# A change to a kernel

A Trainium2 kernel in Tile for eight cores. Each change is traced through the code before it is run; then its result is given, and at the end why.

## The inputs

From the reference program:

~~~python
D_MODEL = 1024
BATCH = 1
SEQ = 512
DEPTH = 1
ATT_HEADS = 8
ATT_HEAD_DIM = 128
KV_LATENT = 256
IDX_HEADS = 8
IDX_DIM = 64
TOPK_MAX = 256
Q_BLOCK = 128
ATT_SCALE = ATT_HEAD_DIM ** -0.5
INDEX_SCALE = (IDX_HEADS ** -0.5) * (IDX_DIM ** -0.5)
DN_HEADS = 8
DN_DK = 128
DN_DV = 128
CONV_WIDTH = 4
CHUNK = 64
N_GROUPS = 4
EXPERTS_PER_GROUP = 8
N_EXPERTS = N_GROUPS * EXPERTS_PER_GROUP
EXPERT_TOPK = 2
EXPERT_FF = 512
MOE_BLOCK = 128
LN_EPS = 1e-5
RMS_EPS = 1e-6
ATT_Q_COLS = ATT_HEADS * ATT_HEAD_DIM
IDX_Q_COLS = IDX_HEADS * IDX_DIM
DN_QK_COLS = DN_HEADS * DN_DK
DN_V_COLS = DN_HEADS * DN_DV
CONV_CH = 2 * DN_QK_COLS + DN_V_COLS
COL_SIZES = (ATT_Q_COLS, KV_LATENT, IDX_Q_COLS, IDX_DIM, IDX_HEADS,
             CONV_CH, DN_HEADS, DN_HEADS, DN_V_COLS, 2 * D_MODEL)
N_IN = sum(COL_SIZES)
SPLITS = tuple(int(v) for v in np.cumsum(COL_SIZES)[:-1])
kernel_name = 'hybrid_dsa_gated_deltanet_hier_moe'
_drawn_inputs = setup_float32
def setup_float32(seed: int = 0) -> dict:
    key = jax.random.key(0)
    ks = jax.random.split(key, 24)
    f32 = jnp.float32
    L, D = DEPTH, D_MODEL
    beta = (8.0 * DEPTH) ** -0.25
    def nrm(k, shape, scale):
        return jax.random.normal(k, shape, f32) * scale
    dt = jnp.exp(jax.random.uniform(ks[10], (L, DN_HEADS), f32, math.log(1e-3), math.log(1e-1)))
    return {
        'x': nrm(ks[0], (BATCH, SEQ, D), 1.0),
        'c': nrm(ks[1], (BATCH, D), 1.0),
        'w_ada': nrm(ks[2], (L, D, 6 * D), 0.1 * D ** -0.5),
        'b_ada': nrm(ks[3], (L, 6 * D), 0.01),
        'w_in': nrm(ks[4], (L, D, N_IN), D ** -0.5),
        'kv_norm_g': 1.0 + nrm(ks[5], (L, KV_LATENT), 0.02),
        'w_uk': nrm(ks[6], (L, ATT_HEADS, KV_LATENT, ATT_HEAD_DIM), KV_LATENT ** -0.5),
        'w_uv': nrm(ks[7], (L, ATT_HEADS, KV_LATENT, ATT_HEAD_DIM), KV_LATENT ** -0.5),
        'conv_w': nrm(ks[8], (L, CONV_WIDTH, CONV_CH), CONV_WIDTH ** -0.5),
        'a_log': jnp.log(jax.random.uniform(ks[9], (L, DN_HEADS), f32, 1.0, 16.0)),
        'dt_bias': dt + jnp.log(-jnp.expm1(-dt)),
        'dn_norm_g': 1.0 + nrm(ks[11], (L, DN_DV), 0.02),
        'w_br_att': nrm(ks[12], (L, ATT_Q_COLS, D), ATT_Q_COLS ** -0.5),
        'w_br_dn': nrm(ks[13], (L, DN_V_COLS, D), DN_V_COLS ** -0.5),
        'w_out': nrm(ks[14], (L, D, D), beta * D ** -0.5),
        'w_route_grp': nrm(ks[15], (L, D, N_GROUPS), D ** -0.5),
        'w_route_exp': nrm(ks[16], (L, D, N_EXPERTS), D ** -0.5),
        'w_gate': nrm(ks[17], (L, N_EXPERTS, D, EXPERT_FF), D ** -0.5),
        'w_up': nrm(ks[18], (L, N_EXPERTS, D, EXPERT_FF), D ** -0.5),
        'w_down': nrm(ks[19], (L, N_EXPERTS, EXPERT_FF, D), beta * EXPERT_FF ** -0.5),
        'ln_g': 1.0 + nrm(ks[20], (L, 2, D), 0.02),
        'ln_b': nrm(ks[21], (L, 2, D), 0.02),
    }
def setup_float32(seed=0):
    import zlib
    import numpy as np
    out = dict(_drawn_inputs(seed))
    spreads = {}
    factors = {'b_ada': 3.471, 'kv_norm_g': 8.0, 'dn_norm_g': 28.463}
    for name, (base, spread) in spreads.items():
        noise = np.random.default_rng([zlib.crc32(name.encode()), seed]).standard_normal(out[name].shape)
        drawn = base * np.exp(spread * noise) if base else spread * noise
        out[name] = jnp.asarray(drawn.astype(out[name].dtype))
    for name, factor in factors.items():
        out[name] = (out[name] * factor).astype(out[name].dtype)
    return out
def setup_inputs():
    return {k: jnp.asarray(v).astype(jnp.bfloat16) for k, v in setup_float32(0).items()}
~~~

## The kernel

This version passes the check below. Parts that the changes do not touch are left out, as marked.

~~~python
# ... lines 1 to 3 stand in the diff
f32 = mybir.dt.float32
bf16 = mybir.dt.bfloat16
f16 = mybir.dt.float16
i32 = mybir.dt.int32
A = mybir.ActivationFunctionType
O = mybir.AluOpType
G8 = [list(range(8))]
NEG = -1e30
ALPHA = 2.0 ** 0.25
LN_EPS = 1e-5
RMS_EPS = 1e-6
ATT_SCALE = 128.0 ** -0.5
IDX_SCALE = (8.0 ** -0.5) * (64.0 ** -0.5)
C_QA, C_KV, C_QI, C_KI, C_WI, C_Q, C_K, C_V, C_A, C_B, C_Z, C_G = (
    0, 1024, 1280, 1792, 1856, 1864, 2888, 3912, 4936, 4944, 4952, 5976)
CAP = 64
# ... lines 20 to 28 left out
def _consts():
# ... lines 30 to 33 left out
    pair = (p[:, None] % 64 == p[None, :] % 64).astype(np.float16)
# ... lines 35 to 40 left out
    iota = np.tile(np.arange(CAP, dtype=np.float16)[None], (128, 1))
# ... lines 42 to 47 left out
def kernel(tc, ins, outs):
    nc = tc.nc
    dbg = getattr(tc, "_dbg", None)
    pid = nc.partition_id()
    V, S, P, T = nc.vector, nc.scalar, nc.gpsimd, nc.tensor
    w_in = ins["w_in"][0]
    K = _consts()
    def kp(ap):
        return ap.rearrange("(k p) f -> p k f", p=128)
    with tc.sbuf_pool(name="sb", bufs=1) as cp, tc.psum_pool(name="ps", bufs=8) as pp:
        def PS(dt=f32):
            return pp.tile([128, 512] if dt == f32 else [128, 1024], dt, tag="ps", name="ps")
        def W(name):
            return cp.tile([128, 4096], bf16, name=name, tag="W", bufs=12)
        def F(name, shape=(128, 512)):
            return cp.tile(list(shape), f32, name=name, tag="F", bufs=7)
        def H(name, shape=(128, 512), dt=f16):
            return cp.tile(list(shape), dt, name=name, tag="H", bufs=18)
        def H2(name, shape, dt=f16):
            return cp.tile(list(shape), dt, name=name, tag="H2", bufs=6)
        def B8(name, shape, dt=f16):
            return cp.tile(list(shape), dt, name=name, tag="B8", bufs=2)
        def B4(name, shape, dt=f16):
            return cp.tile(list(shape), dt, name=name, tag="B4", bufs=3)
        def C(name, shape, dt=f32, **kw):
            return cp.tile(list(shape), dt, name=name, **kw)
        def act(out, in_, func, **kw):
            return S.activation(out, in_, func, **kw)
        def v4(ap):
            return ap.rearrange("p (a b) -> p a b", b=128)
# ... lines 78 to 80 left out
        def LD(out, in_):
            i = nc.sync.dma_start(out=out, in_=in_).ins
            if len(loads) >= 4:
                tc.add_manual_dep(i, loads[-4].name, DEP, reason="few loads in flight")
            loads.append(i)
        rowb = C("rowb", [64, 128], bf16)
        rows = C("rows", [64, 128], bf16)
        V.memset(rowb[:], 0.0)
        V.memset(rows[:], 0.0)
        ident = C("ident", [128, 128], f16)
        identb = C("identb", [128, 128], bf16)
        ccol = C("ccol", [128, 1], bf16)
        nc.scalar.dma_start(out=ident[:], in_=nc.inline_tensor(K["ident"], name="c_ident")[:, :])
# ... lines 94 to 104 left out
        for i in range(4):
            LD(out=x_sb[:, i], in_=x_src[:, i])
        rd = nc.gpsimd.dma_start
        rd(out=sm[:, 0:1], in_=ins["a_log"][0, bass.ds(pid, 1)].partition_broadcast(128))
        rd(out=sm[:, 1:2], in_=ins["dt_bias"][0, bass.ds(pid, 1)].partition_broadcast(128))
        for j in range(3):
            rd(out=rows[6 + 4 * j:10 + 4 * j, :], in_=ins["conv_w"][0][:, bass.ds(pid * 128 + 1024 * j, 128)])
        rd(out=rows[18:20, :], in_=ins["kv_norm_g"][0].rearrange("(k p) -> k p", p=128))
# ... lines 113 to 118 stand in the diff
            for j in range(2):
                k0 = 4 * i + 2 * j
                LD(out=t[:, 2 * j:2 * j + 2], in_=kp(w_in[:, C_QI:C_QI + 584])[:, k0:k0 + 2])
# ... lines 122 to 130 stand in the diff
        def ld_dn(j, c0):
            LD(out=wdn[:, :, 128 * j:128 * j + 128], in_=kp(w_in[:, bass.ds(pid * 128 + c0, 128)]))
        ld_dn(1, C_K)
        wkv = wt0[:, 2048:4096].rearrange("p (k f) -> p k f", k=8)
        LD(out=wkv, in_=kp(w_in[:, C_KV:C_KV + 256]))
        ld_dn(0, C_Q)
        wada2 = W("wada2")
# ... lines 138 to 141 left out
        dmask = C("dmask", [128, 128], bf16)
# ... lines 143 to 146 left out
        nc.gpsimd.dma_start(out=dmask[:], in_=nc.inline_tensor(K["dmask"], name="c_dmask")[:, :])
        wqa = []
# ... lines 149 to 153 left out
        wqa = [wqa[k // 4][:, k % 4] for k in range(8)]
# ... lines 155 to 172 left out
        LD(out=wrt[:, :, 0:4], in_=kp(ins["w_route_grp"][0]))
        LD(out=wrt[:, :, 4:36], in_=kp(ins["w_route_exp"][0]))
# ... lines 175 to 202 left out
        ones16 = C("ones16", [128, 128], f16)
# ... lines 204 to 211 left out
        V.scalar_tensor_tensor(out=tc1[:], in0=tch[:], scalar=1.0, in1=cf[:], op0=O.add, op1=O.mult)
        cond = C("cond", [128, 1], f16)
        V.tensor_scalar(out=cond[:], in0=tc1[:], scalar1=0.5, scalar2=None, op0=O.mult)
        def modpart(w, n, nm):
            mps = PS()
            for m in range(n):
                T.matmul(mps[:, m:m + 1], w[:, 128 * m:128 * m + 128], cond[:, 0:1], start=True, stop=True)
            modm = C("modm" + nm, [128, n])
            V.tensor_copy(modm[:], mps[:, 0:n])
            moda = C("moda" + nm, [128, 8, n])
            with tc.collective(replica_groups=G8, shared_outs=[moda[:]], sems=1, stream="mod" + nm) as cc:
                cc.remote_dma_broadcast_einops(moda[:], modm[:], remote_sem=cc.sems[0], repeat="R p f -> S p R f")
                cc.wait_inc(cc.sems[0], 16, acquire=[moda[:]])
            return moda
# ... lines 226 to 232 left out
        for t in range(4):
# ... lines 234 to 240 left out
            else:
                act(dst, src, A.Copy)
            if t == 1:
                bps = PS(bf16)
                T.transpose(bps[:, 0:64], rowb[:, :], identb[0:64, 0:64])
                bcol = C("bcol", [128, 48])
                V.tensor_copy(bcol[:], bps[:, 0:48])
                for o in (8, 32):
# ... lines 249 to 260 stand in the diff
        def bc(ap, n=64):
            return ap.unsqueeze(2).broadcast_to([128, 8, n])
        def bc4(ap, h, n=64):
            return ap[:, 4 * h:4 * h + 4].unsqueeze(2).broadcast_to([128, 4, n])
        wk32 = F("wk32", (128, 8, 64))
        wkhl = H2("wkhl", [128, 8, 2, 64])
        hof = F("hof", (128, 8, 64))
# ... lines 268 to 273 left out
        V.tensor_tensor(out=wab2[:], in0=wab[:], in1=bc(sc1, 2), op=O.mult)
        V.tensor_tensor(out=shl[:, :, 1], in0=sh1, in1=shl[:, :, 0], op=O.subtract)
# ... lines 276 to 293 left out
        with tc.issue_after(shi):
            smf = C("smf", [128, 2])
            V.tensor_copy(smf[:], sm[:])
            eal = C("eal", [128, 1])
            act(eal[:], smf[:, 0:1], A.Exp)
        av = C("av", [128, 4])
        V.tensor_scalar(out=av[:], in0=ab[:, 0:8:2], scalar1=smf[:, 1:2], scalar2=None, op0=O.add)
        ax = C("ax", [128, 4])
        V.tensor_scalar(out=ax[:], in0=av[:], scalar1=-1.0, scalar2=None, op0=O.mult)
        V.tensor_tensor(out=ax[:], in0=ax[:], in1=av[:], op=O.min)
        ex = C("ex", [128, 4])
# ... lines 305 to 308 left out
        V.tensor_scalar(out=beta[:], in0=tb[:], scalar1=1.0, scalar2=0.5, op0=O.add, op1=O.mult)
# ... lines 310 to 315 left out
        for h in range(2):
            hs = slice(4 * h, 4 * h + 4)
            V.tensor_tensor(out=wk32[:, hs], in0=wA2[h], in1=bc4(sc1, h), op=O.mult)
            act(wkhl[:, hs, 0], wk32[:, hs], A.Copy)
            V.tensor_tensor(out=hlo[:, hs], in0=hof[:, hs], in1=hhi[:, hs], op=O.subtract)
            V.tensor_tensor(out=wkhl[:, hs, 1], in0=wk32[:, hs], in1=wkhl[:, hs, 0], op=O.subtract)
        for k in (0, 2, 3, 4):
# ... lines 323 to 337 stand in the diff
            for hl in (hhi, hlo):
                for g_ in range(2):
                    sl = slice(64 * g_, 64 * g_ + 64)
                    fl = dict(start=k == 0 and hl is hhi, stop=k == 7 and hl is hlo, skip_group_check=True)
                    T.matmul(qtok[sl, 0:256], hl[:, k], wA[k][:, 256 * g_:256 * g_ + 256], **fl)
        kps = PS()
# ... lines 344 to 349 stand in the diff
        kb2 = C("kb2", [64, 2])
        V.tensor_copy(kb2[:], kbp[0:64, 0:2])
        V.tensor_tensor(out=kb[0:64, :], in0=kb2[:, 0:1], in1=kb2[:, 1:2], op=O.add)
        qh = cp.tile([128, 4, 64], f16, name="qh", tag="HH", bufs=16)
        ql_ = cp.tile([128, 4, 64], f16, name="ql_", tag="HH", bufs=16)
        act(qh[:].rearrange("p a b -> p (a b)"), qtok[:, 0:256], A.Copy)
        V.tensor_tensor(out=ql_[:].rearrange("p a b -> p (a b)"), in0=qtok[:, 0:256],
                        in1=qh[:].rearrange("p a b -> p (a b)"), op=O.subtract)
# ... lines 358 to 374 left out
        act(kh[:], kps[:], A.Identity, bias=kb[:, 0:1])
        V.scalar_tensor_tensor(out=kl[:], in0=kps[:], scalar=kb[:, 0:1], in1=kh[:], op0=O.add, op1=O.subtract)
        for g_ in range(2):
            sl = slice(64 * g_, 64 * g_ + 64)
            for k in range(8):
                for hl in (hhi, hlo):
                    T.matmul(wps[sl, 0:4], hl[:, k], wA[k][:, 576 + 4 * g_:580 + 4 * g_],
# ... lines 382 to 431 stand in the diff
        sq = H("sq")
        act(sq[:], kT[:], A.Square)
        wk_ = F("wk_", (128, 256))
        for g_ in range(2):
            sl = slice(64 * g_, 64 * g_ + 64)
            V.tensor_tensor(out=wk_[sl], in0=sps[sl, 256 * g_:256 * g_ + 256], in1=cb[sl, 256 * g_:256 * g_ + 256],
                            op=O.add)
# ... lines 439 to 455 stand in the diff
                T.matmul(gps[:, 128 * n:128 * n + 128], ghl[:, i, n:n + 1].broadcast_to([128, 128]), tri16,
                         start=i == 0, stop=i == 1)
# ... lines 458 to 481 stand in the diff
        V.reciprocal(bkk[:], rs8[:])
# ... lines 483 to 501 stand in the diff
        zg = H("zg", (128, 4, 128))
        def zmm(i):
            ps = PS()
            for n in (0, 1):
                for k in range(8):
                    T.matmul(ps[:, 128 * n:128 * n + 128], hT[:, k, 128 * (2 * i + n):128 * (2 * i + n) + 128],
                             wdn[:, k, 384:512], start=k == 0, stop=k == 7)
            tz = F("tz", (128, 256))
# ... lines 510 to 516 stand in the diff
            return cp.tile([128, 2, 128], f16, name=name, tag="HH", bufs=16)
        def f2(t):
            return t[:].rearrange("p a b -> p (a b)")
        for l in range(7):
            for hf in range(2):
                t = HH(f"bl{l}{hf}")
                eng = V if l < 2 else P
                eng.tensor_tensor(out=t[:], in0=LT[:, 2 * hf:2 * hf + 2],
                                  in1=lvl[:, l].unsqueeze(1).broadcast_to([128, 2, 128]), op=O.mult)
# ... lines 526 to 532 stand in the diff
                        T.transpose(xp[:, 128 * n:128 * n + 128], z[:, n], ident[:])
                    x_ = HH(f"X{hf}")
                    act(f2(x_), xp[:, 0:256], A.Copy)
                    Xc[hf] = x_
        csq = F("csq", (64, 256))
        css = C("css", [64, 1])
        act(csq[:], ckp[0:64, 0:256], A.Square, accum_out=css[:])
        cms = C("cms", [64, 1])
        V.tensor_scalar(out=cms[:], in0=css[:], scalar1=1.0 / 256, scalar2=RMS_EPS, op0=O.mult, op1=O.add)
        crs = C("crs", [64, 1])
# ... lines 543 to 548 stand in the diff
        with tc.collective(replica_groups=G8, shared_outs=[ck[:]], sems=1, stream="ckv") as cc:
            cc.remote_dma_broadcast_einops(ck[:], cko[:], remote_sem=cc.sems[0],
                                           repeat="R (a b) f -> S (R a) b f", sizes={"a": 16, "b": 4})
            cc.wait_inc(cc.sems[0], 16, acquire=[ck[:]])
        with tc.issue_after(lti):
            eGr = H("eGr")
            act(eGr[:], gps[:], A.Exp)
# ... lines 556 to 561 left out
            etl = C("etl", [128, 4])
            act(etl[:], tl[:], A.Exp)
            dgl = C("dgl", [128, 2, 128], f16)
            for n in range(1, 3):
                P.tensor_scalar(out=dgl[:, n - 1], in0=ident[:], scalar1=gl[:, n:n + 1], scalar2=0.0, op0=O.mult,
                                op1=O.add)
            rk = C("rk", [128, 4])
            P.tensor_tensor(out=rk[:], in0=rs8[:], in1=mhalf[:, 0:4], op=O.pow)
            bke = C("bke", [128, 4])
            V.tensor_tensor(out=bke[:], in0=bkk[:], in1=eG[:], op=O.mult)
# ... lines 572 to 587 stand in the diff
            for hh in range(4):
                for c in range(2):
                    o = (hh * 2 + c) * 128
                    T.transpose(ps[:, o:o + 128], wuk[:, 4 * h2 + hh, c], identb[:])
            act(wukT[:, 4 * h2:4 * h2 + 4], ps[:, :], A.Copy)
        gsc = C("gsc", [128, 2])
        V.tensor_scalar(out=gsc[:], in0=col[:, 18:20], scalar1=ATT_SCALE, scalar2=None, op0=O.mult)
        ckT = H2("ckT", [128, 2, 512])
        def mk_ckT():
            ctp = PS(f16)
            for c in range(2):
                for t in range(4):
                    T.transpose(ctp[:, 512 * c + 128 * t:512 * c + 128 * t + 128], ck[:, t, 128 * c:128 * c + 128],
                                ident[:])
            act(ckT[:].rearrange("p a b -> p (a b)"), ctp[:, :], A.Copy)
        def mk_ql(c):
            if c == 0:
                box["ql"] = H2("ql", [128, 2, 512])
            ps = PS()
            for h in range(8):
                T.matmul(ps[:, 64 * h:64 * h + 64], wukT[:, h, c], box["qa"][:, h], start=True, stop=True)
            act(box["ql"][:, c], ps[:], A.Copy, scale=gsc[:, c:c + 1])
        def gate(j, i):
            if j == 0 and i == 0:
                box["gts"] = H2("gts", [128, 8, 2, 64])
            ps = PS()
            for k in range(8):
                T.matmul(ps[:, 0:256], wgt[:, k, 128 * j:128 * j + 128], hT[:, k, 256 * i:256 * i + 256],
                         start=k == 0, stop=k == 7)
            tg = F("tg", (128, 256))
# ... lines 618 to 631 stand in the diff
            tb2 = C("tb2", [64, 128])
            V.tensor_copy(tb2[:], top[64:128, :])
            mn = C("mn", [64, 128])
            V.tensor_tensor(out=mn[:, 0:127], in0=top[0:64, 0:127], in1=tb2[:, 126::-1], op=O.min)
            V.tensor_tensor(out=mn[:, 127:128], in0=top[0:64, 127:128], in1=tb2[:, 127:128], op=O.max)
            thr = C("thr", [128, 1])
            V.reduce_max(thr[0:64, :], mn[:], axis=mybir.AxisListType.X)
            V.tensor_copy(thr[64:128, :], thr[0:64, :])
            def kperm(t):
                return t[:].rearrange("p (a b) -> p b a", b=4)
            bv = bia[:].rearrange("p (b a) -> p b a", b=4)
            V.tensor_scalar(out=bv, in0=kperm(isc), scalar1=thr[:, 0:1], scalar2=NEG, op0=O.is_lt, op1=O.mult)
            V.tensor_tensor(out=bv, in0=bv, in1=kperm(cb), op=O.add)
# ... lines 645 to 647 left out
        def att_s(j):
# ... lines 649 to 666 left out
        def att_p(j):
            pr, dg = at[j]["pr"], at[j]["dg"]
            ptp = PS()
            for b in range(4):
                T.matmul(ptp[:, 128 * b:128 * b + 128], pr[:, 128 * b:128 * b + 128], dg[:], start=True, stop=True)
            pT = H("pT")
            V.tensor_copy(pT[:], ptp[:])
            at[j]["pT"] = pT
        def att_o(j):
# ... lines 676 to 682 left out
            act(olT[:, 0, js], ol[:, 0:128], A.Copy, scale=col[:, 18:19])
            V.tensor_scalar(out=olT[:, 1, js], in0=ol[:, 128:256], scalar1=col[:, 19:20], scalar2=None, op0=O.mult)
        def att_y():
            yps = PS()
            for h in range(8):
                for c in range(2):
# ... lines 689 to 716 stand in the diff
                    T.matmul(p2[:, 0:256], ident[:], f2(Xc[hf]), start=True, stop=False, skip_group_check=True)
                    for n in range(2):
                        T.matmul(p2[:, 128 * n:128 * n + 128], Zc[hf][:, n], Pm[hf][:, n], start=False,
                                 stop=True, skip_group_check=True)
                    xn = HH(f"X{hf}")
# ... lines 722 to 763 stand in the diff
        for hf in range(2):
            for n in range(2):
                m = 2 * hf + n
                ns = slice(128 * m, 128 * m + 128)
                T.matmul(ups[:, ns], Zc[hf][:, n], vti[:, m], start=m == 0, stop=m == 0, skip_group_check=True)
                if m > 0:
                    T.matmul(wtp[:, ns], kti[:, m], Zc[hf][:, n], start=True, stop=True)
# ... lines 771 to 776 left out
        def scan(n):
            ns = slice(128 * n, 128 * n + 128)
            y = cp.tile([128, 128], f16, name="yv", bufs=2)
            S16 = sc["S"]
            if n > 0:
                T.matmul(ups[:, ns], WT[:, n], S16[:], start=False, stop=True, skip_group_check=True)
            act(y[:], ups[:, ns], A.Copy)
            if n > 0:
                T.matmul(ops_[:, ns], qTe[:, ns], S16[:], start=True, stop=False, skip_group_check=True)
            if n < 3:
                sp2 = PS()
                if n > 0:
                    T.matmul(sp2[:, 0:128], dgl[:, n - 1], S16[:], start=True, stop=False)
                T.matmul(sp2[:, 0:128], ktl[:, n], y[:], start=n == 0, stop=True)
                Sn = cp.tile([128, 128], f16, name="S16", bufs=2)
                act(Sn[:], sp2[:, 0:128], A.Copy)
                sc["S"] = Sn
            T.matmul(ops_[:, ns], qkT[:, n], y[:], start=n == 0, stop=True, skip_group_check=True)
        oss = C("oss", [128, 4])
        orr = C("orr", [128, 4])
        on = H("on", (128, 4, 128))
# ... lines 798 to 822 stand in the diff
                                   in1=zg[:, n], op0=O.mult, op1=O.mult)
            T.transpose(otp[:, 128 * n:128 * n + 128], on[:, n], ident[:])
        gh = C("gh", [128, 1])
        V.tensor_scalar(out=gh[:], in0=col[:, 20:21], scalar1=0.5, scalar2=None, op0=O.mult)
        ydn = H("ydn")
        act(ydn[:], otp[:, 0:512], A.Copy, scale=gh[:, 0:1])
        yda = H("yda", (128, 8, 64))
# ... lines 830 to 832 left out
            cc.wait_inc(cc.sems[0], 16, acquire=[yda[:]])
        att_p(2)
# ... lines 835 to 841 stand in the diff
            cc.remote_dma_broadcast_einops(gta[:].rearrange("p r j f -> p r (j f)"),
                                           box["gts"][:].rearrange("p s j f -> p s (j f)"),
# ... lines 844 to 847 left out
        V.tensor_tensor(out=G2[:], in0=col[:, 21:29], in1=s2p, op=O.mult)
        B2 = C("B2", [128, 8])
# ... lines 850 to 865 stand in the diff
            grow.append(gr)
        xa = C("xa", [128, 512])
        P.tensor_scalar(out=xa[:], in0=xts[:], scalar1=ALPHA, scalar2=0.0, op0=O.mult, op1=O.add)
        wr2 = C("wr2", [128, 8, 36], f16)
        V.tensor_tensor(out=wr2[:], in0=wrt[:], in1=bc(G2[:], 36), op=O.mult)
        B2r = H("B2r", (128, 8, 64))
# ... lines 872 to 892 left out
        V.tensor_tensor(out=m2[:], in0=r3(brd), in1=gta[:, :, 1, :], op=O.mult)
        bra = proj64(wbr[1], yat)
        m1 = F("m1", (128, 8, 64))
        V.tensor_tensor(out=m1[:], in0=r3(bra), in1=gta[:, :, 0, :], op=O.mult)
        mg = H("mg", (128, 8, 64))
        V.tensor_tensor(out=mg[:], in0=m1[:], in1=m2[:], op=O.add)
# ... lines 899 to 923 left out
        V.tensor_tensor(out=yg[:], in0=yo[:], in1=grow[0][:], op=O.mult)
# ... lines 925 to 941 left out
        V.tensor_tensor(out=lgt[:], in0=rps[0:64, 0:36], in1=rbias[:], op=O.add)
# ... lines 943 to 945 left out
        V.tensor_scalar(out=goh[:], in0=lgt[:, 0:4], scalar1=gm[:, 0:1], scalar2=NEG, op0=O.is_lt, op1=O.mult)
        ngm = C("ngm", [64, 1])
        V.tensor_scalar(out=ngm[:], in0=gm[:], scalar1=-1.0, scalar2=None, op0=O.mult)
        lem = C("lem", [64, 4, 8])
        V.tensor_tensor(out=lem[:], in0=lgt[:, 4:36].rearrange("p (a b) -> p a b", a=4),
                        in1=goh[:].unsqueeze(2).broadcast_to([64, 4, 8]), op=O.add)
# ... lines 952 to 958 left out
        V.tensor_scalar(out=nt1[:], in0=t8[:, 0:1], scalar1=-1.0, scalar2=None, op0=O.mult)
# ... lines 960 to 964 left out
        V.scalar_tensor_tensor(out=dn2[:], in0=e2[:], scalar=1.0, in1=gsum[:], op0=O.add, op1=O.mult)
# ... lines 966 to 968 left out
        V.tensor_scalar(out=pe2[:], in0=pe[:], scalar1=rdn2[:, 0:1], scalar2=None, op0=O.mult)
        mgate = C("mgate", [64, 32], f16)
        V.scalar_tensor_tensor(out=mgate[:], in0=lef, scalar=t8[:, 1:2], in1=pe2[:], op0=O.is_ge, op1=O.mult)
        allg = C("allg", [128, 4, 32], f16)
        with tc.collective(replica_groups=G8, shared_outs=[allg[:]], sems=1, stream="gate") as cc:
# ... lines 974 to 980 left out
        P.tensor_tensor(out=x1a[:], in0=n16[:], in1=lnf[0][:], op=O.mult)
        P.tensor_tensor(out=x1a[:], in0=x1a[:], in1=lnf[1][:], op=O.add)
# ... lines 983 to 985 left out
        V.tensor_scalar(out=sel[:], in0=gat[:], scalar1=0.0, scalar2=None, op0=O.is_gt)
# ... lines 987 to 996 left out
        V.tensor_tensor(out=pos[:], in0=pps[:, 0:16], in1=self_, op=O.mult)
        pos16 = C("pos16", [128, 16], f16)
        V.tensor_scalar(out=pos16[:], in0=pos[:], scalar1=-1.0, scalar2=None, op0=O.add)
# ... lines 1000 to 1004 left out
        V.tensor_scalar(out=gf[:], in0=gat[:].rearrange("p a b -> p (a b)"), scalar1=0.5, scalar2=None, op0=O.mult)
# ... lines 1006 to 1085 left out
        V.tensor_tensor(out=yg2[:], in0=fps[:], in1=grow[1][:], op=O.mult)
        n2 = F("n2")
        layer_norm(yg2[:], x1a[:], n2[:], "2")
        V.tensor_tensor(out=n2[:], in0=n2[:], in1=lnr[:, 2], op=O.mult)
        x2 = H("x2", dt=bf16)
        V.tensor_tensor(out=x2[:], in0=n2[:], in1=lnr[:, 3], op=O.add)
# ... lines 1092 to 1101 left out
~~~

## The check

Each version is built for the chip and then run in the instruction-level simulator with its race detector on. The run must end, and the outputs must be finite and agree with the reference within bounds. A version can fail by a data race, a semaphore race, a deadlock, NaN or inf, wrong values, a read of memory that it has not written, or a refusal by the build. The simulator fills memory that was never written with NaN and refuses most reads of bytes that still belong to an earlier tile. Tile gives a tile its slot at its first write; tiles of one tag take their slots in the order in which the code first writes them, while other ready work may be reordered; a deadlock over slots is found when the kernel is built.

## Change 1, to the kernel above

~~~diff
--- before.py
+++ after.py
@@ -1,3 +1,4 @@
+from contextlib import nullcontext
 import numpy as np
 import concourse.bass as bass
 from concourse import mybir
@@ -113,6 +114,9 @@
         rd(out=rows[20:21, :], in_=ins["dn_norm_g"][0].rearrange("(k p) -> k p", p=128))
         rd(out=rows[21:29, :], in_=ins["ln_g"][0, 0].rearrange("(k p) -> k p", p=128))
         rd(out=rows[29:37, :], in_=ins["ln_b"][0, 0].rearrange("(k p) -> k p", p=128))
+        wab = C("wab", [128, 8, 2], bf16)
+        for j, c0 in enumerate((C_A, C_B)):
+            LD(out=wab[:, :, j:j + 1], in_=kp(w_in[:, bass.ds(pid + c0, 1)]))
         wA = []
         for i in range(2):
             t = W(f"wA{i}")[:, 0:2336].rearrange("p (k f) -> p k f", k=4)
@@ -122,9 +126,6 @@
             wA.append(t)
         wA2 = [t[:, :, 512:576] for t in wA]
         wA = [wA[k // 4][:, k % 4] for k in range(8)]
-        wab = C("wab", [128, 8, 2], bf16)
-        for j, c0 in enumerate((C_A, C_B)):
-            LD(out=wab[:, :, j:j + 1], in_=kp(w_in[:, bass.ds(pid + c0, 1)]))
         blob = C("blob", [128, 320 + 7 * 128], f16)
         LD(out=blob[:], in_=nc.inline_tensor(K["blob"], name="c_blob")[:, :])
         wdn = W("wdn")[:].rearrange("p (k f) -> p k f", k=8)
@@ -249,12 +250,8 @@
                     V.tensor_scalar(out=bcol[:, o:o + 8], in0=bcol[:, o:o + 8], scalar1=1.0, scalar2=None, op0=O.add)
         xo = H("xo", (128, 8, 64), bf16)
         V.tensor_copy(xo[:], xT[:, :, bass.ds(pid * 64, 64)])
-        cps2 = PS(bf16)
-        T.transpose(cps2[:, 0:64], rows[:, :], identb[0:64, 0:64])
-        col = C("col", [128, 64])
-        V.tensor_copy(col[:], cps2[:, 0:64])
         wrmp = PS()
-        for i in range(8):
+        for i in range(14):
             T.matmul(wrmp[:], ident[:], x_sb[:, i % 4, 0:512], start=True, stop=True)
         mod1 = modsum(moda1, 16, 0, "s1")
         sh1, sc1 = mod1[:, 0:8], mod1[:, 8:16]
@@ -323,15 +320,6 @@
             hTv(k)
         for k in (1, 5, 6):
             hTa(k)
-        cdg = B4("cdg", [128, 12, 128])
-        for i in (4, 5, 6, 7, 0, 1, 2, 3, 8, 9, 10, 11):
-            P.tensor_scalar(out=cdg[:, i], in0=ident[:], scalar1=col[:, 6 + i:7 + i], scalar2=0.0,
-                            op0=O.mult, op1=O.add)
-        tri16 = blob[:, 0:128]
-        pair = C("pair", [128, 128])
-        P.tensor_copy(pair[:], blob[:, 128:256])
-        iota = blob[:, 256:320]
-        lvl = blob[:, 320:1216].rearrange("p (a b) -> p a b", a=7)
         qtok = PS()
         wps = PS()
         for k in range(8):
@@ -344,6 +332,19 @@
         def kmm(a, b):
             for k in range(a, b):
                 T.matmul(kps[:], wkhl[:, k], xT[:, k], start=k == 0, stop=k == 7)
+        cps2 = PS(bf16)
+        T.transpose(cps2[:, 0:64], rows[:, :], identb[0:64, 0:64])
+        col = C("col", [128, 64])
+        V.tensor_copy(col[:], cps2[:, 0:64])
+        cdg = B4("cdg", [128, 12, 128])
+        for i in (4, 5, 6, 7, 0, 1, 2, 3, 8, 9, 10, 11):
+            P.tensor_scalar(out=cdg[:, i], in0=ident[:], scalar1=col[:, 6 + i:7 + i], scalar2=0.0,
+                            op0=O.mult, op1=O.add)
+        tri16 = blob[:, 0:128]
+        pair = C("pair", [128, 128])
+        P.tensor_copy(pair[:], blob[:, 128:256])
+        iota = blob[:, 256:320]
+        lvl = blob[:, 320:1216].rearrange("p (a b) -> p a b", a=7)
         kmm(0, 3)
         kb = C("kb", [128, 1])
         V.memset(kb[:], 0.0)
@@ -382,50 +383,63 @@
                              start=k == 0 and hl is hhi, stop=k == 7 and hl is hlo)
         wix = C("wix", [128, 4])
         V.tensor_scalar(out=wix[:], in0=wps[:, 0:4], scalar1=IDX_SCALE, scalar2=None, op0=O.mult)
+        state = {"r": 0, "pin": None}
         acc = F("acc")
+        box = {}
         def iscore(j):
             ips = PS()
             T.matmul(ips[:], qT2[0][:, j], kh[:], start=True, stop=False)
             T.matmul(ips[:], qT2[1][:, j], kh[:], start=False, stop=False)
             T.matmul(ips[:], qT2[0][:, j], kl[:], start=False, stop=True)
             rl = F("rl")
-            act(rl[:], ips[:], A.Relu)
+            box["rl"] = act(rl[:], ips[:], A.Relu).ins
             if j == 0:
                 V.tensor_scalar(out=acc[:], in0=rl[:], scalar1=wix[:, 0:1], scalar2=None, op0=O.mult)
             else:
                 V.scalar_tensor_tensor(out=acc[:], in0=rl[:], scalar=wix[:, j:j + 1], in1=acc[:],
                                        op0=O.mult, op1=O.add)
-        def dproj(j):
-            ps = PS()
-            for k in range(8):
+        def dproj(j, a=0, b=8):
+            if a == 0:
+                box["p"] = PS()
+            ps = box["p"]
+            for k in range(a, b):
                 T.matmul(ps[:], wdn[:, k, 128 * j:128 * j + 128], hT[:, k], start=k == 0, stop=k == 7)
+            if b < 8:
+                return None
             raw = H("raw", (128, 516))
             P.memset(raw[:, 0:3], 0.0)
             act(raw[:, 3:515], ps[:], A.Copy)
             return raw
-        def dconv(j, raw):
-            ps2 = PS()
-            for i in range(4):
+        def dconv(j, raw, a=0, b=4):
+            if a == 0:
+                box["c"] = PS()
+            ps2 = box["c"]
+            for i in range(a, b):
                 T.matmul(ps2[:], cdg[:, 4 * j + i], raw[:, i:i + 512], start=i == 0, stop=i == 3)
+            if b < 4:
+                return None
             th = F("th")
             act(th[:], ps2[:], A.Tanh, scale=0.5)
             s = H(f"s{j}")
-            V.scalar_tensor_tensor(out=s[:], in0=th[:], scalar=1.0, in1=ps2[:], op0=O.add, op1=O.mult)
+            with (tc.issue_after(state["pin"]) if state["pin"] is not None else nullcontext()):
+                box["s"] = V.scalar_tensor_tensor(out=s[:], in0=th[:], scalar=1.0, in1=ps2[:], op0=O.add,
+                                                  op1=O.mult).ins
             return s
         for j in range(4):
             iscore(j)
         rawk = dproj(1)
-        lnx = C("lnx", [128, 4])
-        act(lnx[:], ex[:], A.Ln, bias=1.0)
-        wrm = C("wrm", [128, 1])
-        act(wrm[:], ex[:, 0:1], A.Exp)
-        sp_ = C("sp_", [128, 4])
-        V.scalar_tensor_tensor(out=sp_[:], in0=av[:], scalar=0.0, in1=lnx[:], op0=O.max, op1=O.add)
-        g = C("g", [128, 4])
-        V.tensor_scalar(out=g[:], in0=sp_[:], scalar1=eal[:, 0:1], scalar2=-1.0, op0=O.mult, op1=O.mult)
-        ghl = C("ghl", [128, 2, 4], f16)
-        V.tensor_copy(ghl[:, 0], g[:])
-        V.tensor_tensor(out=ghl[:, 1], in0=g[:], in1=ghl[:, 0], op=O.subtract)
+        with tc.issue_after(box["rl"]):
+            lnx = C("lnx", [128, 4])
+            act(lnx[:], ex[:], A.Ln, bias=1.0)
+            wrm = C("wrm", [128, 1])
+            act(wrm[:], ex[:, 0:1], A.Exp)
+            sp_ = C("sp_", [128, 4])
+            V.scalar_tensor_tensor(out=sp_[:], in0=av[:], scalar=0.0, in1=lnx[:], op0=O.max, op1=O.add)
+            g = C("g", [128, 4])
+            V.tensor_scalar(out=g[:], in0=sp_[:], scalar1=eal[:, 0:1], scalar2=-1.0, op0=O.mult, op1=O.mult)
+            ghl = C("ghl", [128, 2, 4], f16)
+            V.tensor_copy(ghl[:, 0], g[:])
+            V.tensor_tensor(out=ghl[:, 1], in0=g[:], in1=ghl[:, 0], op=O.subtract)
         sps = PS()
         T.matmul(sps[:], pair[:], acc[:], start=True, stop=True)
         kT = dconv(1, rawk)
@@ -439,17 +453,20 @@
         isc = F("isc")
         act(isc[:], sps[:], A.Copy)
         top = C("top", [128, 128])
-        state = {"r": 0}
         def topk(n=1):
             for _ in range(n):
                 r = state["r"]
                 if r >= 16:
                     return
-                V.max(top[:, 8 * r:8 * r + 8], wk_[:])
-                if r < 15:
-                    V.match_replace(out=wk_[:], in_to_replace=top[:, 8 * r:8 * r + 8], in_values=wk_[:],
-                                    imm_value=-3e38)
+                with (tc.issue_after(state["pin"]) if state["pin"] is not None else nullcontext()):
+                    V.max(top[:, 8 * r:8 * r + 8], wk_[:])
+                    if r < 15:
+                        V.match_replace(out=wk_[:], in_to_replace=top[:, 8 * r:8 * r + 8], in_values=wk_[:],
+                                        imm_value=-3e38)
                 state["r"] += 1
+        topk(1)
+        state["pin"] = box["s"]
+        topk(1)
         gps = PS()
         for n in range(4):
             for i in range(2):
@@ -458,24 +475,13 @@
         gcp = PS()
         for i in range(2):
             T.matmul(gcp[:, 0:4], tri16, ghl[:, i], start=i == 0, stop=i == 1)
-        rawq = dproj(0)
         ckp = PS()
         for k in range(8):
             T.matmul(ckp[0:64, 0:256], hhi[:, k], wkv[:, k], start=k == 0, stop=k == 7)
-        Gc = C("Gc", [128, 4])
-        V.tensor_copy(Gc[:], gcp[:, 0:4])
-        Gl = C("Gl", [128, 4])
-        V.tensor_copy(Gl[:], gps[:, 127:512:128])
-        dT = F("dT", (128, 4, 128))
-        for n in range(4):
-            V.scalar_tensor_tensor(out=dT[:, n], in0=gps[:, 128 * n:128 * n + 128], scalar=Gc[:, n:n + 1],
-                                   in1=dmask[:], op0=O.subtract, op1=O.add)
-        dT16 = H("dT16", (128, 4, 128))
-        act(dT16[:], dT[:], A.Exp)
         ssq_ps = PS()
         for n in range(4):
             T.matmul(ssq_ps[:, n:n + 1], sq[:, 128 * n:128 * n + 128], ones16[:, 0:1], start=True, stop=True)
-        rawv = dproj(2)
+        rawq = dproj(0, 0, 3)
         rs8 = C("rs8", [128, 4])
         V.tensor_scalar(out=rs8[:], in0=ssq_ps[:, 0:4], scalar1=4 * RMS_EPS, scalar2=None, op0=O.add)
         bkk = C("bkk", [128, 4])
@@ -483,19 +489,34 @@
         V.tensor_tensor(out=bkk[:], in0=bkk[:], in1=beta[:], op=O.mult)
         bkl = C("bkl", [128, 2, 4], bf16)
         V.tensor_copy(bkl[:, 0], bkk[:])
-        V.tensor_tensor(out=bkl[:, 1], in0=bkk[:], in1=bkl[:, 0], op=O.subtract)
+        state["pin"] = V.tensor_tensor(out=bkl[:, 1], in0=bkk[:], in1=bkl[:, 0], op=O.subtract).ins
         brow = PS()
         for n in range(4):
             for i in range(2):
                 T.matmul(brow[:, 128 * n:128 * n + 128], bkl[:, i, n:n + 1].broadcast_to([128, 128]), identb[:],
                          start=i == 0, stop=i == 1)
-        moda2 = modpart(wada2, 32, "2")
+        rawq = dproj(0, 3, 8)
+        topk(1)
+        Gc = C("Gc", [128, 4])
+        V.tensor_copy(Gc[:], gcp[:, 0:4])
+        nGc = C("nGc", [128, 4])
+        V.tensor_scalar(out=nGc[:], in0=Gc[:], scalar1=-1.0, scalar2=None, op0=O.mult)
+        Gl = C("Gl", [128, 4])
+        V.tensor_copy(Gl[:], gps[:, 127:512:128])
+        dT = F("dT", (128, 4, 128))
+        for n in range(4):
+            act(dT[:, n], gps[:, 128 * n:128 * n + 128], A.Identity, bias=nGc[:, n:n + 1])
+        P.tensor_tensor(out=dT[:], in0=dT[:], in1=dmask[:].unsqueeze(1).broadcast_to([128, 4, 128]), op=O.add)
+        dT16 = H("dT16", (128, 4, 128))
+        act(dT16[:], dT[:], A.Exp)
         kTs = H("kTs")
-        V.tensor_tensor(out=kTs[:], in0=kT[:], in1=brow[:], op=O.mult)
+        state["pin"] = V.tensor_tensor(out=kTs[:], in0=kT[:], in1=brow[:], op=O.mult).ins
         kkp = PS()
         for n in range(4):
             ns = slice(128 * n, 128 * n + 128)
             T.matmul(kkp[:, ns], kT[:, ns], kTs[:, ns], start=True, stop=True)
+        topk(1)
+        topk(2)
         LT = H("LT", (128, 4, 128))
         lti = V.tensor_tensor(out=LT[:].rearrange("p a b -> p (a b)"), in0=kkp[:],
                               in1=dT16[:].rearrange("p a b -> p (a b)"), op=O.mult).ins
@@ -510,7 +531,6 @@
             act(tz[:], ps[:, 0:256], A.Tanh, scale=0.5)
             V.scalar_tensor_tensor(out=zg[:, 2 * i:2 * i + 2].rearrange("p a b -> p (a b)"), in0=tz[:], scalar=1.0,
                                    in1=ps[:, 0:256], op0=O.add, op1=O.mult)
-        zmm(0)
         Zc, Xc, bl = [None] * 2, [None] * 2, [[None] * 7 for _ in range(2)]
         idb = ident[:].unsqueeze(1).broadcast_to([128, 2, 128])
         def HH(name):
@@ -526,7 +546,7 @@
                 bl[hf][l] = t
                 if l == 0:
                     z = HH(f"Z{hf}")
-                    V.tensor_tensor(out=z[:], in0=idb, in1=t[:], op=O.subtract)
+                    state["pin"] = V.tensor_tensor(out=z[:], in0=idb, in1=t[:], op=O.subtract).ins
                     Zc[hf] = z
                     xp = PS(f16)
                     for n in range(2):
@@ -543,6 +563,9 @@
         P.tensor_tensor(out=crs[:], in0=cms[:], in1=mhalf[0:64, 0:1], op=O.pow)
         cko = C("cko", [64, 256], f16)
         act(cko[:], ckp[0:64, 0:256], A.Copy, scale=crs[:, 0:1])
+        topk(2)
+        qT = dconv(0, rawq)
+        moda2 = modpart(wada2, 32, "2")
         mod2 = modsum(moda2, 32, 16, "s2")
         gt1, sh2, sc2, gt2 = (mod2[:, 8 * i:8 * i + 8] for i in range(4))
         ck = H2("ck", [128, 4, 256])
@@ -572,16 +595,15 @@
             bkh = C("bkh", [128, 4])
             V.tensor_tensor(out=bkh[:], in0=beta[:], in1=rk[:], op=O.mult)
             V.tensor_scalar(out=bkh[:], in0=bkh[:], scalar1=0.5, scalar2=None, op0=O.mult)
-        box = {}
-        def qa_half(i):
+        def qa_part(i):
             if i == 0:
                 box["qa"] = H("qa", (128, 8, 64))
             qap = PS()
-            for h in range(4):
+            for h in range(2):
                 for k in range(8):
-                    T.matmul(qap[:, 64 * h:64 * h + 64], wqa[k][:, 128 * (4 * i + h):128 * (4 * i + h) + 128],
+                    T.matmul(qap[:, 64 * h:64 * h + 64], wqa[k][:, 128 * (2 * i + h):128 * (2 * i + h) + 128],
                              hhi[:, k], start=k == 0, stop=k == 7)
-            act(box["qa"][:, 4 * i:4 * i + 4].rearrange("p a b -> p (a b)"), qap[:, 0:256], A.Copy)
+            act(box["qa"][:, 2 * i:2 * i + 2].rearrange("p a b -> p (a b)"), qap[:, 0:128], A.Copy)
         wukT = B4("wukT", [128, 8, 2, 128], bf16)
         def uk(h2):
             ps = PS(bf16)
@@ -618,14 +640,6 @@
             act(tg[:], ps[:, 0:256], A.Tanh, scale=0.5)
             P.tensor_scalar(out=box["gts"][:, 4 * i:4 * i + 4, j, :], in0=tg[:].rearrange("p (s f) -> p s f", s=4),
                             scalar1=1.0, scalar2=0.5, op0=O.add, op1=O.mult)
-        fill = [lambda: zmm(1), lambda: qa_half(0), lambda: qa_half(1), lambda: uk(0), lambda: uk(1),
-                lambda: mk_ckT(), lambda: (mk_ql(0), mk_ql(1)),
-                lambda: gate(0, 0), lambda: gate(0, 1), lambda: gate(1, 0), lambda: gate(1, 1)]
-        fill.reverse()
-        def fil(n=1):
-            for _ in range(n):
-                if fill:
-                    fill.pop()()
         bia = F("bia")
         def threshold():
             topk(16)
@@ -689,28 +703,81 @@
                     T.matmul(yps[:, 64 * h:64 * h + 64], wuv[:, h, c], olT[:, c, 64 * h:64 * h + 64], start=c == 0,
                              stop=c == 1)
             return yps
-        FILLS = {1: 0, 2: 0, 3: 1, 4: 2, 5: 3, 6: 1}
+        fine = []
+        def piece(f):
+            fine.append(f)
+        for a in (0, 2, 4, 6):
+            piece(lambda a=a: box.__setitem__("rawv", dproj(2, a, a + 2)))
+        for a in (0, 2):
+            piece(lambda a=a: box.__setitem__("vT", dconv(2, box["rawv"], a, a + 2)))
+        piece(lambda: qk())
+        for a in range(4):
+            piece(lambda a=a: qa_part(a))
+        piece(lambda: kv_t())
+        piece(lambda: uk(0))
+        piece(lambda: uk(1))
+        piece(lambda: mk_ckT())
+        piece(lambda: (mk_ql(0), mk_ql(1)))
+        for i in range(2):
+            piece(lambda i=i: zmm(i))
+        for j in range(2):
+            for i in range(2):
+                piece(lambda j=j, i=i: gate(j, i))
+        fine.reverse()
+        def fil(n=1, after=None):
+            for _ in range(n):
+                if fine:
+                    with (tc.issue_after(after) if after is not None else nullcontext()):
+                        fine.pop()()
+        def qk():
+            sqq = H("sq")
+            act(sqq[:], qT[:], A.Square)
+            qkp = PS()
+            for n in range(4):
+                ns = slice(128 * n, 128 * n + 128)
+                T.matmul(qkp[:, ns], kT[:, ns], qT[:, ns], start=True, stop=True)
+            sq2 = PS()
+            for n in range(4):
+                T.matmul(sq2[:, n:n + 1], sqq[:, 128 * n:128 * n + 128], ones16[:, 0:1], start=True, stop=True)
+            qe = C("qe", [128, 4])
+            V.tensor_scalar(out=qe[:], in0=sq2[:, 0:4], scalar1=4 * RMS_EPS, scalar2=128.0 * RMS_EPS, op0=O.add,
+                            op1=O.mult)
+            qTe = H("qTe")
+            P.tensor_tensor(out=qTe[:], in0=qT[:], in1=eGr[:], op=O.mult)
+            qkT = H("qkT", (128, 4, 128))
+            V.tensor_tensor(out=qkT[:].rearrange("p a b -> p (a b)"), in0=qkp[:],
+                            in1=dT16[:].rearrange("p a b -> p (a b)"), op=O.mult)
+            box.update(qe=qe, qTe=qTe, qkT=qkT)
+        def kv_t():
+            vT = box["vT"]
+            ktp = PS(f16)
+            for n in range(4):
+                T.transpose(ktp[:, 128 * n:128 * n + 128], kT[:, 128 * n:128 * n + 128], ident[:])
+            vtp = PS(f16)
+            for n in range(4):
+                T.transpose(vtp[:, 128 * n:128 * n + 128], vT[:, 128 * n:128 * n + 128], ident[:])
+            ktl, kti, vti = H("ktl", (128, 4, 128)), H("kti", (128, 4, 128)), H("vti", (128, 4, 128))
+            def sc4(v):
+                return v[:].unsqueeze(2).broadcast_to([128, 4, 128])
+            V.tensor_tensor(out=kti[:], in0=v4(ktp[:, 0:512]), in1=sc4(bke), op=O.mult)
+            V.tensor_tensor(out=vti[:], in0=v4(vtp[:, 0:512]), in1=sc4(bkh), op=O.mult)
+            V.tensor_tensor(out=ktl[:, 0:3], in0=v4(ktp[:, 0:384]),
+                            in1=etl[:, 0:3].unsqueeze(2).broadcast_to([128, 3, 128]), op=O.mult)
+            box.update(ktl=ktl, kti=kti, vti=vti)
+        TK = {1: 2, 2: 1, 3: 2, 4: 1, 5: 2, 6: 2}
+        FA = {1: 1, 2: 1, 3: 1, 4: 1, 5: 1, 6: 1}
+        FB = {1: 1, 2: 1, 3: 1, 4: 1, 5: 1, 6: 3}
         for l in range(1, 7):
             Pm = [None] * 2
             for hf in range(2):
                 p1 = PS()
                 for n in range(2):
-                    T.matmul(p1[:, 128 * n:128 * n + 128], bl[hf][l][:, n], Xc[hf][:, n], start=True, stop=True)
+                    pe_ = T.matmul(p1[:, 128 * n:128 * n + 128], bl[hf][l][:, n], Xc[hf][:, n], start=True,
+                                   stop=True).ins
                 pm = HH(f"Pm{hf}")
                 act(f2(pm), p1[:, 0:256], A.Copy, scale=-1.0)
                 Pm[hf] = pm
-            if l == 1:
-                qT = dconv(0, rawq)
-            elif l == 2:
-                vT = dconv(2, rawv)
-            elif l == 3:
-                sqq = H("sq")
-                act(sqq[:], qT[:], A.Square)
-                qkp = PS()
-                for n in range(4):
-                    ns = slice(128 * n, 128 * n + 128)
-                    T.matmul(qkp[:, ns], kT[:, ns], qT[:, ns], start=True, stop=True)
-            fil(FILLS[l])
+            fil(FA[l], pe_)
             for hf in range(2):
                 if l < 6:
                     p2 = PS()
@@ -722,42 +789,26 @@
                     act(f2(xn), p2[:, 0:256], A.Copy)
                 p3 = PS()
                 for n in range(2):
-                    T.matmul(p3[:, 128 * n:128 * n + 128], Pm[hf][:, n], Zc[hf][:, n], start=True, stop=True)
+                    pe_ = T.matmul(p3[:, 128 * n:128 * n + 128], Pm[hf][:, n], Zc[hf][:, n], start=True,
+                                   stop=True).ins
                 zn = HH(f"Z{hf}")
-                V.tensor_tensor(out=f2(zn), in0=p3[:, 0:256], in1=f2(Zc[hf]), op=O.add)
+                state["pin"] = V.tensor_tensor(out=f2(zn), in0=p3[:, 0:256], in1=f2(Zc[hf]), op=O.add).ins
                 Zc[hf] = zn
                 if l < 6:
                     Xc[hf] = xn
-            topk(1)
-            if l == 3:
-                sq2 = PS()
-                for n in range(4):
-                    T.matmul(sq2[:, n:n + 1], sqq[:, 128 * n:128 * n + 128], ones16[:, 0:1], start=True, stop=True)
-                qe = C("qe", [128, 4])
-                V.tensor_scalar(out=qe[:], in0=sq2[:, 0:4], scalar1=4 * RMS_EPS, scalar2=128.0 * RMS_EPS, op0=O.add,
-                                op1=O.mult)
-                qTe = H("qTe")
-                P.tensor_tensor(out=qTe[:], in0=qT[:], in1=eGr[:], op=O.mult)
-                qkT = H("qkT", (128, 4, 128))
-                V.tensor_tensor(out=qkT[:].rearrange("p a b -> p (a b)"), in0=qkp[:],
-                                in1=dT16[:].rearrange("p a b -> p (a b)"), op=O.mult)
-            elif l == 4:
-                ktp = PS(f16)
-                for n in range(4):
-                    T.transpose(ktp[:, 128 * n:128 * n + 128], kT[:, 128 * n:128 * n + 128], ident[:])
-                vtp = PS(f16)
-                for n in range(4):
-                    T.transpose(vtp[:, 128 * n:128 * n + 128], vT[:, 128 * n:128 * n + 128], ident[:])
-                ktl, kti, vti = H("ktl", (128, 4, 128)), H("kti", (128, 4, 128)), H("vti", (128, 4, 128))
-                def sc4(v):
-                    return v[:].unsqueeze(2).broadcast_to([128, 4, 128])
-                V.tensor_tensor(out=kti[:], in0=v4(ktp[:, 0:512]), in1=sc4(bke), op=O.mult)
-                V.tensor_tensor(out=vti[:], in0=v4(vtp[:, 0:512]), in1=sc4(bkh), op=O.mult)
-                V.tensor_tensor(out=ktl[:, 0:3], in0=v4(ktp[:, 0:384]),
-                                in1=etl[:, 0:3].unsqueeze(2).broadcast_to([128, 3, 128]), op=O.mult)
-                topk(16)
-            elif l == 5:
-                threshold()
+            fil(FB[l], pe_)
+            topk(TK[l])
+        qe, qTe, qkT, ktl, kti, vti = (box[n] for n in ("qe", "qTe", "qkT", "ktl", "kti", "vti"))
+        threshold()
+        dgv = [[], []]
+        for i, gv in enumerate((gt1, gt2)):
+            gp = C(f"gp{i}", [128, 8])
+            V.tensor_scalar(out=gp[:], in0=gv, scalar1=1.0, scalar2=None, op0=O.add)
+            for h in range(2):
+                t = H(f"dgv{i}{h}", (128, 4, 128))
+                P.tensor_tensor(out=t[:], in0=ident[:].unsqueeze(1).broadcast_to([128, 4, 128]),
+                                in1=gp[:, 4 * h:4 * h + 4].unsqueeze(2).broadcast_to([128, 4, 128]), op=O.mult)
+                dgv[i].append(t)
         wtp = PS()
         ups = PS()
         WT = H("WT", (128, 4, 128))
@@ -798,25 +849,29 @@
         def osq_(n):
             osq = F("osq", (128, 128))
             act(osq[:], ops_[:, 128 * n:128 * n + 128], A.Square, accum_out=oss[:, n:n + 1])
+        fil(1)
+        scan(0)
+        fil(1)
         att_s(0)
-        scan(0)
-        att_s(1)
         scan(1)
         osq_(0)
-        att_p(0)
+        att_s(1)
+        fil(1)
         scan(2)
         osq_(1)
-        att_s(2)
+        fil(1)
         scan(3)
+        att_p(0)
         osq_(2)
         osq_(3)
         V.scalar_tensor_tensor(out=oss[:], in0=oss[:], scalar=1.0 / 128, in1=qe[:], op0=O.mult, op1=O.add)
         P.tensor_tensor(out=orr[:], in0=oss[:], in1=mhalf[:, 0:4], op=O.pow)
+        att_s(2)
+        att_p(1)
         att_o(0)
-        att_p(1)
         att_s(3)
+        fil()
         att_o(1)
-        fil()
         otp = PS(f16)
         for n in range(4):
             V.scalar_tensor_tensor(out=on[:, n], in0=ops_[:, 128 * n:128 * n + 128], scalar=orr[:, n:n + 1],
@@ -835,7 +890,7 @@
         fil()
         att_o(2)
         att_p(3)
-        while fill:
+        while fine:
             fil()
         gta = H2("gta", [128, 8, 2, 64])
         with tc.collective(replica_groups=G8, shared_outs=[gta[:]], sems=1, stream="gts") as cc:
@@ -850,16 +905,11 @@
         V.tensor_tensor(out=B2[:], in0=col[:, 29:37], in1=s2p, op=O.mult)
         V.tensor_tensor(out=B2[:], in0=B2[:], in1=sh2, op=O.add)
         grow = []
-        for i, gv in enumerate((gt1, gt2)):
-            gp = C(f"gp{i}", [128, 8])
-            V.tensor_scalar(out=gp[:], in0=gv, scalar1=1.0, scalar2=None, op0=O.add)
-            dgv = H2(f"dgv{i}", [128, 8, 128])
-            P.tensor_tensor(out=dgv[:], in0=ident[:].unsqueeze(1).broadcast_to([128, 8, 128]), in1=bc(gp[:], 128),
-                            op=O.mult)
+        for i in range(2):
             ps = PS()
             for t in range(4):
                 for h in range(2):
-                    T.matmul(ps[64 * h:64 * h + 64, 128 * t:128 * t + 128], ones16[:, 0:64], dgv[:, 4 * h + t],
+                    T.matmul(ps[64 * h:64 * h + 64, 128 * t:128 * t + 128], ones16[:, 0:64], dgv[i][h][:, t],
                              start=True, stop=True)
             gr = C(f"grow{i}", [128, 512], f32)
             act(gr[:], ps[:], A.Copy)
~~~

### Trace

1. The hunks, in order.
   - Import: `nullcontext`.
   - `wab` loads move ahead of `wA`.
   - `cps2`/`col` move down and `wrmp` runs 14 matmuls.
   - `cdg`, `tri16`, `pair`, `iota`, `lvl` move below `kmm`.
   - `state`/`box` are created earlier; `dproj` and `dconv` can run in parts through `box["p"]`/`box["c"]` (tag ps, 8 slots); Ln work gets `issue_after`.
   - `topk` is pinned on VectorE and spread out; `dT` moves to ScalarE and GpSimd with new `nGc`.
   - `dconv(0)` and `modpart(wada2...)` move; `zmm(0)` leaves its old place.
   - `qa_half` becomes `qa_part`; `fill` becomes `fine`; `qk` and `kv_t` become functions.
   - `dgv` becomes four H tiles, earlier; the scan/attention order changes.

2. Early moves. `wab` has its own C tile and takes the same address expression; the loads' manual edges go only to `loads[-4]`, always an earlier load. `col` is used in printed lines first by `cdg`, now just after `V.tensor_copy(col[:], cps2[:, 0:64])`. `tri16` and `pair` are next used at `gps` and `sps`, `lvl` in the `bl` loop, all later. Lines 276 to 293 and others between are left out, so an unseen earlier use cannot be examined. `wrmp` indexes `x_sb[:, i % 4, 0:512]`, i up to 13, so 13 % 4 = 1: in range, each matmul a full 512-column fp32 bank.

3. Split projection. `dproj(0, 0, 3)`: a = 0 opens `box["p"]`, k = 0 has `start=True`, k = 1, 2 accumulate, returns None. `dproj(0, 3, 8)` takes the same tile, k = 7 stops, and raw is evacuated. Could `brow` between the halves clear the partial sum? The Trainium skill's PSUM page limits what `first_mm` clears to the bank it writes, and two live tiles of `pp` never share a bank. No other `dproj` opens between. For the value projection, a = 0, 2, 4 store None in `box["rawv"]` and a = 6 stores raw; `dconv(2, ...)` runs two pieces later. Its a = 0 piece sets `vT` to None, its a = 2 piece the real tile. `kv_t` comes after.

4. PSUM slots. Is there a point with eight live tiles all waiting on later code? At `kkp`: `gps`, `ckp` must stay; `gcp` ends at `Gc`, `ssq_ps` at `rs8`, `box["p"]` at raw, `brow` at `kTs`. Even before those evacuate, the total is six, with `kkp` seventh. Inside the level loop: one open piece bank plus two p1, then p2 and p3, with evacuations written immediately after. `qk` opens two, `kv_t` two, each read within its piece. `wtp`, `ups`, `ops_` stay open over the scan, with `sp2`, `ctp` and the zmm bank brief; attention's tiles in lines 649 to 682 are partly left out. No full set appears in the printed lines.

5. Manual edges. Could `issue_after` close a cycle? `pe_` is a TensorE matmul already traced when `fil(FA[l], pe_)` runs, so edges go only from it to later TensorE instructions. `state["pin"]` is always an earlier VectorE instruction: `box["s"]`, `bkl`, `kTs`, `z`, `zn`. `box["rl"]` is the fourth Relu and precedes Ln. The nested pair in `dconv` constrains different engines. Each of these manual edges points forward, as does the order of first writes within a tag, so these alone close no cycle.

6. Top-k count. Before the loop: 1+1+1+1+2+2 = 8 rounds. `TK` sums to 2+1+2+1+2+2 = 10, capped by `if r >= 16`. By l = 5 the count reads 16 (10, 11, 13, 14, 16), so all 128 columns of `top` are written before `threshold()`. `topk` first runs after both halves of `wk_` are written. The last round skips `match_replace`, as it should.

7. Piece count. `fine` holds 4 + 2 + 1 + 4 + 1 + 2 + 1 + 1 + 2 + 4 = 22. The loop pops two at each of l = 1 to 5 and four at l = 6: 14. The fourteen are value projection (4), its convolution (2), `qk`, `qa_part` (4), `kv_t`, `uk(0)`, `uk(1)`. So `qe, qTe, qkT, ktl, kti, vti` all exist when unpacked. Both functions are defined before the loop, though after the lambdas, which resolve names at call.
   Next come `mk_ckT` before `scan(0)` and `mk_ql` before `att_s(0)`. Then `zmm(0)` after `att_s(1)` and `zmm(1)` before `scan(3)`, so `zg` is whole before `on`. The four gates follow: the `fil()` calls after `att_s(3)` and `att_p(2)` pop the first two, and `while fine` drains the last two ahead of `gta`.

8. `dT`. Old: (gps − Gc) + dmask. New: ScalarE Identity with `bias=nGc[:, n:n + 1]` gives gps − Gc; GpSimd adds `dmask` in place. GpSimd touches only SBUF here, so its lack of PSUM access is respected. Shapes are [128, 4, 128] on both sides. `nGc` is written from `Gc` on VectorE before use, and Tile orders that pair. Values agree.

9. `qa_part` and `dgv`. Parts i = 0..3 write `qa[:, 2i:2i+2]`, 2 × 64 = 128 columns, from `qap[:, 0:128]`; weight columns start at 128(2i + h), last 896. Complete. `dgv[i][h][:, t]` carries `gp` column 4h + t, the column the old `dgv[:, 4 * h + t]` carried. `gt1`, `gt2` come from `mod2`, earlier.

10. Pool slots. Do four held `dgv` tiles exhaust H (18)? Around `att_s(1)`: `qTe`, `qkT`, `ktl`, `WT`, four `dgv`, then `zg` make nine. `kti` and `vti` end at `ups` and `wtp`, `qa` at `mk_ql`. Attention's pr and pT add a few: `att_p(1)` now precedes `att_o(0)`, so two `pT` are live together. `xo` and other H tiles from left-out lines add an uncertain handful, but about five slots remain. Each H tile is 1024 bytes, below raw's 1032, so nothing grows; H2 loses two tiles.
   HH: twelve `bl` tiles plus Z and X for both halves make 16; `Pm0` takes the slot of `bl1_0` after p1, and `zn` the one of `Pm` after p3. That order is unchanged, and the new pieces take no HH tile.
   F: `isc`, `wk_`, `bia` persist, and `th`, `tz`, `tg`, `osq` end promptly.

11. Longer weight lifetimes. `wdn` is now held until `zmm(1)`. A later W load waits on it, but `zmm` needs only `wdn` and `hT`, so nothing waits in a ring unless a piece ahead needs such a load. `wada2` is released by `modpart` well before `uk`. The W loads in lines 149 to 172 are left out, so this cannot be closed to the last slot.

12. Weighing. No printed line yields a cycle, a missing write or a value change. The main residue is a slot deadlock in tag H or W through left-out tiles. The riskiest new access is the partial sum in `box["p"]` held across other matmuls, closed by its own bank and `start=k == 0`. The forecast is a pass.

Verdict before the run: it passes the check (chance of passing: 77 in 100).

### Result

The version passed the check.

## Why change 1 passed

A near version read memory that it had not written, or went out of bounds:

~~~text
concourse.bass_interp.WorkerFailure: Worker process crashed during simulation: 1 (exit code 1), 2 (exit code 1), 3 (exit code 1), 4 (exit code 1), 5 (exit code 1), 6 (exit code 1), 8 (exit code 1)
Worker 1 raised RuntimeError: Attempt to read data for sbuf tensor zg_786 (id: 116) accessed memory that's potentially conflicting with
- s0_782 (line 66, id: 114)
(The other workers' errors are in this exception's `raised`, and on stderr.)
~~~

From that version to this one (the hunks that bear on the fault; 12 others are left out):

~~~diff
--- before.py
+++ after.py
@@ -837,21 +854,23 @@
         fil(1)
         att_s(0)
-        att_s(1)
         scan(1)
         osq_(0)
-        att_p(0)
+        att_s(1)
+        fil(1)
         scan(2)
         osq_(1)
-        att_s(2)
+        fil(1)
         scan(3)
+        att_p(0)
         osq_(2)
         osq_(3)
         V.scalar_tensor_tensor(out=oss[:], in0=oss[:], scalar=1.0 / 128, in1=qe[:], op0=O.mult, op1=O.add)
         P.tensor_tensor(out=orr[:], in0=oss[:], in1=mhalf[:, 0:4], op=O.pow)
+        att_s(2)
+        att_p(1)
         att_o(0)
-        att_p(1)
         att_s(3)
+        fil()
         att_o(1)
-        fil()
         otp = PS(f16)
         for n in range(4):
~~~

The place most exposed is `zg`: `zmm(i)` writes only `zg[:, 2 * i:2 * i + 2]`, yet the loop `for n in range(4)` reads `in1=zg[:, n]` for all four. Both writers are now queued pieces, so only the number of `fil` calls ahead of that loop makes `zg` whole.

In this version the level loop pops 14 pieces. `fil(1)` before `scan(0)` takes `mk_ckT` and the next one takes `mk_ql`. The `fil(1)` after `att_s(1)` runs `zmm(0)`, and the one after `osq_(1)` runs `zmm(1)`, both ahead of `on`.

The near version lacks those last two calls. Its only pop between `att_s(0)` and `otp = PS(f16)` is the `fil()` after `att_o(1)`. Its piece list and its loop's pops are not printed; the left-out hunks are given as not bearing on the fault, so they are taken to be as here, and that pop is piece 17, `zmm(0)`. So `zg[:, 2]` and `zg[:, 3]` are read before `zmm(1)` is even issued, and a dependency tracker cannot order a read behind a write that comes later in the code.

The message says a read of `zg_786` met bytes of `s0_782`. Both are `H` tiles, and `s0` had held that slot. The reading instruction is not named; likely it is the `scalar_tensor_tensor` at n = 2. The deciding order comes from the code, and the refusal of an earlier tile's bytes from the stated check.

The kernel before the change called `zmm(0)` directly and had `zmm(1)` first in `fill`.

The trace in hindsight. Step 7 decided it: 22 pieces, 14 popped in the loop, then `mk_ckT`, `mk_ql`, `zmm(0)`, `zmm(1)`, "so `zg` is whole before `on`". The recount agrees.

Step 3 is false in "`dconv(2, ...)` runs two pieces later": after the a = 6 projection piece, the convolution starts in the very next piece, and its second half is the one two later. Step 4 is also loose in counting `wtp` among the banks that stay open over the scan: `scan` uses `WT`, `ups` and `ops_`, and no printed line of it touches `wtp`. The bank count only gets smaller by this.

The final weighing ranked `box["p"]` as the riskiest access, whereas the near run broke at `zg`.

Steps 2, 4, 10 and 11 leaned on left-out lines; step 10's "about five slots remain" was an estimate. The result settles that neither a PSUM, H or W slot deadlock nor an early use of `col` occurs in this build and simulation. The chip was not run.

To carry over. When producers are moved into a queue of filler pieces, count the pops up to each reader and check that every slice the reader's loop touches has already been written by a popped piece.
